# A change to a kernel

A Trainium2 kernel in raw Bass. Each change is traced through the code before it is run; then its result is given, and at the end why.

## The inputs

From the reference program:

~~~python
D_MODEL = 1024
BATCH = 1
SEQ = 512
DEPTH = 1
GRID_W = 64
CTX_LEN = 256
N_ADA = 6
DIFF_HEADS = 8
DIFF_DH = 64
Q_W = 2 * DIFF_HEADS * DIFF_DH
K_W = 2 * DIFF_HEADS * DIFF_DH
V_W = DIFF_HEADS * 2 * DIFF_DH
ATTN_OUT = V_W
Q_BLK = 128
ROPE_BASE = 10000.0
SGU_CHUNK = 128
SGU_GROUPS = 8
SGU_W = 1024
SGU_GROUP_W = SGU_W // SGU_GROUPS
Z_W = 2 * SGU_W
GATE_W = 2 * D_MODEL
IN_W = Q_W + K_W + V_W + Z_W + GATE_W
PEER_HEADS = 8
PEER_N_KEYS = 128
PEER_N_EXPERTS = PEER_N_KEYS * PEER_N_KEYS
PEER_TOPK = 16
PEER_PK_DIM = 128
PEER_Q_DIM = 2 * PEER_PK_DIM
PEER_BLK = 128
RMS_EPS = 1e-6
DEPTH_2 = 2
N_MIXERS = 2
RWKV_HEAD = 64
RWKV_HEADS = D_MODEL // RWKV_HEAD
DECAY_LORA = 64
AAA_LORA = 64
MV_LORA = 32
GATE_LORA = 160
GN_EPS = 64e-5
N_RWKV_BRANCHES = 6
ATT_HEADS = 16
QK_HEAD = 64
V_HEAD = 64
Q_LORA = 256
KV_LORA = 128
IDX_HEADS = 8
IDX_DIM = 64
TOPK_MAX = 256
Q_BLOCK = 128
DSA_IN = Q_LORA + KV_LORA + IDX_DIM + IDX_HEADS
REL_BUCKETS = 32
REL_MAX_DIST = 128
def setup_inputs(seed=0):
    out = dict(first_inputs(seed))
    for name, value in second_inputs(seed + 1).items():
        if name != "x":
            out[name + "_2"] = value
    return out
def setup_inputs(seed=0):
    import zlib
    import numpy as np
    out = dict(_drawn_inputs(seed))
    spreads = {}
    factors = {'g_pre_mix': 4.968,
     'g_post_mix': 6.045,
     'g_post_ffn': 8.0,
     'b_gate': 8.0,
     'lambda_q1': 4.087,
     'lambda_q2': 8.0,
     'lambda_k2': 3.921,
     'subln_g': 7.364,
     'sgu_ln_g': 7.849,
     'sgu_ln_b': 7.892,
     'sgu_b': 7.763,
     'rwkv_w1_2': 5.348,
     'rwkv_w2_2': 5.242,
     'rwkv_a0_2': 5.475,
     'rwkv_k_k_2': 8.0,
     'rwkv_k_a_2': 5.014,
     'rwkv_lnx_g_2': 8.0,
     'rwkv_lnx_b_2': 8.0,
     'dsa_q_norm_g_2': 8.0,
     'dsa_kv_norm_g_2': 8.0,
     'dsa_kidx_g_2': 8.0,
     'dsa_kidx_b_2': 8.0,
     'ffn_conv_b_2': 5.959}
    for name, (base, spread) in spreads.items():
        noise = np.random.default_rng([zlib.crc32(name.encode()), seed]).standard_normal(out[name].shape)
        drawn = base * np.exp(spread * noise) if base else spread * noise
        out[name] = __import__('jax').numpy.asarray(drawn.astype(out[name].dtype))
    for name, factor in factors.items():
        out[name] = (out[name] * factor).astype(out[name].dtype)
    return out
~~~

## The kernel

This version passes the check below. Parts that the changes do not touch are left out, as marked.

~~~python
from contextlib import ExitStack, contextmanager
import numpy as np
import concourse.bass as bass
from concourse import mybir
F32 = mybir.dt.float32
F32R = mybir.dt.float32r
U32 = mybir.dt.uint32
ALU = mybir.AluOpType
ACT = mybir.ActivationFunctionType
AX = mybir.AxisListType
P = 128
D = 1024
T = 512
CTX = 256
KD = D // P
TT = T // P
# ... lines 17 to 19 left out
LK = T + CTX
GATHER_BASE = {"u": 110, "v": 116}
SEM_BASE = 120
@contextmanager
def phase(nc, *names, also=()):
    with ExitStack() as ctx:
        sems = [ctx.enter_context(nc.semaphore(n, num=SEM_BASE + i)) for i, n in enumerate(names)]
        yield sems
        first = min([SEM_BASE, *(sem.num for sem in also)])
        nc.all_engine_barrier(sems_to_clear=range(first, SEM_BASE + len(names)))
def gather_semaphores(nc, ctx, table, slots):
    first = GATHER_BASE[table]
    return [ctx.enter_context(nc.semaphore(f"{table}{n}_rows_loaded", num=first + n)) for n in range(slots)]
# ... lines 33 to 42 left out
def tensors(nc, ctx):
    def sb(name, shape, dt=F32):
        return ctx.enter_context(nc.sbuf_tensor(name, shape, dt, allow_name_mangling=True))
    def ps(name, shape, dt=F32):
        return ctx.enter_context(nc.psum_tensor(name, shape, dt, allow_name_mangling=True))
    return sb, ps
# ... lines 49 to 53 left out
def modulation(nc, d, x, rstd):
    tiles = LK // P
    NB, BW = 12, W
# ... lines 57 to 61 left out
        sb, ps = tensors(nc, ctx)
# ... lines 63 to 129 left out
def split_pair(nc, ctx, name, tokens=T):
    sb, _ = tensors(nc, ctx)
# ... lines 132 to 145 left out
def premix(nc, d, x, rstd, split):
    CT = CTX // P
    tiles = CT + TT
    with phase(nc, "vec_loaded", "ident_loaded", "rows_done", "turned", "hi_done", "copied", "dve_steps") as (
            vec_loaded, ident_loaded, rows_done, turned, hi_done, copied, dve_steps), ExitStack() as ctx:
        sb, ps = tensors(nc, ctx)
# ... lines 152 to 154 left out
        ident = sb("pm_ident", [P, P])
# ... lines 156 to 188 left out
def join_rms(nc, d, x_in, y, g_post, gate_at, x_out, hT_out=None, split=None, g_pre=None, shift_at=None):
    order = [(w, i) for n in range(TT + 2) for w, i in (("y", n), ("x", n - 2)) if 0 <= i < TT and (w == "y" or g_pre)]
    place = {what: n + 1 for n, what in enumerate(order)}
    with phase(nc, "row0_loaded", "row1_loaded", "row2_loaded", "row3_loaded", "vec_loaded", "rows_done", "x_done", "turned",
# ... lines 193 to 195 left out
        sb, ps = tensors(nc, ctx)
# ... lines 197 to 202 left out
        gt = sb("jr_gt", [P, D])
# ... lines 204 to 206 left out
        ident = sb("jr_ident", [P, P])
        hT = sb("jr_hT", [P, 2, KD, P])
        acc = ps("jr_acc", [P, 2, KD, P])
        loaded = (row0_loaded, row1_loaded, row2_loaded, row3_loaded)
# ... lines 211 to 295 left out
def diff_attention(nc, d, split):
# ... lines 297 to 300 left out
    with phase(nc, "ctx_loaded", "kv_loaded", "q_loaded", "small_loaded", "turn_ready", "turned", "turn_copied",
# ... lines 302 to 308 left out
        sb, ps = tensors(nc, ctx)
# ... lines 310 to 317 left out
        ident = sb("at_ident", [P, P])
# ... lines 319 to 525 left out
def input_products(nc, d, h):
    RING, NB, G = 8, 16, 8
    U, V, GA, GS, Y = 3 * D, 4 * D, 5 * D, 6 * D, 0
    first_col = [V, V + W, U, U + W, D, D + W, 2 * D, 2 * D + W, 0, W, GA, GA + W, GS, GS + W, Y, Y + W]
    KV, Q = (4, 5, 6, 7), (8, 9)
    tiles = [6 if b in KV else 4 for b in range(NB)]
    before = [sum(tiles[:b]) for b in range(NB + 1)]
# ... lines 533 to 537 left out
    with phase(nc, "r0_loaded", "r1_loaded", "r2_loaded", "r3_loaded", "r4_loaded", "r5_loaded", "r6_loaded", "r7_loaded",
# ... lines 539 to 545 left out
        sb, ps = tensors(nc, ctx)
# ... lines 547 to 561 left out
        ident = sb("ip_ident", [P, P])
        acc = ps("ip_acc", [P, 8, W])
        gs = z[:, :, D:2 * D]
        loaded = (r0_loaded, r1_loaded, r2_loaded, r3_loaded, r4_loaded, r5_loaded, r6_loaded, r7_loaded)
# ... lines 566 to 592 left out
        with nc.Block() as block:
            @block.sync
            def _(sp):
                def load(n):
                    b, k = divmod(n, KD)
                    src = w_sgu if b >= 14 else w_in
                    if n >= RING:
                        sp.wait_ge(w_lo, n - RING + 1)
                    sp.dma_start(raw[:, n % RING], src[:, k, first_col[b]:first_col[b] + W]).then_inc(loaded[n % RING], 16)
# ... lines 602 to 620 left out
                for slot in range(RING):
                    sp.wait_ge(stored[slot], 16 * (sum(tiles[b] for b in stores) // RING))
            @block.tensor
            def _(pe):
# ... lines 625 to 640 left out
                for b in range(NB):
# ... lines 642 to 651 left out
                    if b == 5:
                        pe.wait_ge(gated, G)
# ... lines 654 to 660 left out
            def _(act):
                def hi(n):
                    act.wait_ge(loaded[n % RING], 16 * (n // RING + 1))
# ... lines 664 to 671 left out
                act.dma_start(ident[:], d["ident"]).then_inc(small_loaded, 16)
# ... lines 673 to 759 left out
def mix_and_query(nc, d, x):
    CR, QB = 16, 4
    with phase(nc, "a0_loaded", "a1_loaded", "a2_loaded", "a3_loaded", "o0_loaded", "o1_loaded", "c0_loaded", "c1_loaded", "c2_loaded",
# ... lines 763 to 771 left out
        sb, ps = tensors(nc, ctx)
# ... lines 773 to 775 left out
        gt = sb("mq_gt", [P, D])
# ... lines 777 to 781 left out
        ident = sb("mq_ident", [P, P])
        gates = sb("mq_gates", [P, 2, D])
# ... lines 784 to 815 left out
        def query_bank(b, t):
            first = C[b] + (2 if b == 0 else 1) * (t // 2)
# ... lines 818 to 824 left out
        with nc.Block() as block:
            @block.sync
            def _(sp):
# ... lines 828 to 840 left out
                def load_gates(i):
                    if i:
                        sp.wait_ge(combined, i)
                    sp.dma_start(gates[:, 0], d["ga"][tok(i), :]).then_inc(gates_loaded, 16)
                    sp.dma_start(gates[:, 1], d["gy"][tok(i), :]).then_inc(gates_loaded, 16)
# ... lines 846 to 902 left out
                for slot in range(4):
                    sp.wait_ge(q_stored[slot], 16 * QB)
# ... lines 905 to 989 left out
            def _(act):
# ... lines 991 to 1029 left out
                act.dma_start(ident[:], d["ident"]).then_inc(vec_loaded, 16)
                act.dma_start(gt[:], vec(2)).then_inc(vec_loaded, 16)
# ... lines 1032 to 1111 left out
            def _(dve):
                step = Steps(dve, dve_steps)
                def combine(i):
# ... lines 1115 to 1119 left out
                    step(dve.tensor_tensor(halves(c), pair(A[i]), halves(gates[:, 0]), ALU.mult))
                    dve.tensor_tensor(c, c, gates[:, 1], ALU.add).then_inc(rows_ready, 1)
                    dve.wait_ge(rows_ready, i + 1)
                    dve.sem_inc(combined, 1)
# ... lines 1124 to 1126 left out
                def join(i):
# ... lines 1128 to 1132 left out
                    dve.scalar_tensor_tensor(halves(r), pair(O[i]), st[:, i, 1:2], halves(gt[:]), ALU.mult,
# ... lines 1134 to 1145 left out
                step(dve.tensor_tensor(gt[:], gt[:], rows[:, 0], ALU.mult), wait=False)
# ... lines 1147 to 1163 left out
PH = 8
TK = 16
NK = 128
HK = PH * TK
SEG = 2 * PH
LOW = -3.0e38
RB = 32
ND = T - P
NR = 6
CB = 4
# ... lines 1174 to 1180 stand in the diff
    LOOPS = ND // GT // BODY
    GROUPS = BODY * LOOPS
    CAND = 112
    GATHER_AT = {22: 2, 23: 2, 24: 2, 29: 2, 34: 4, 39: 4, 44: 4, 49: 4, 53: 4, 58: 4}
    EXP_AT = (13, 25, 38, 52)
    TURN_AT = (0, 10, 21, 34)
    QUERY_AT = {2: 8, 3: 20}
    TAIL = CHOICE + GROUPS
    LATE = SLOTS
    with phase(nc, "u0_loaded", "u1_loaded", "u2_loaded", "u3_loaded", "u_hi", "u_lo", "h_done", "gelu_done",
               "h0_stored", "h1_stored", "h2_stored", "h3_stored",
               "row0_loaded", "row1_loaded", "row2_loaded", "row3_loaded", "small_loaded", "squared", "rooted",
               "turned", "turn_copied", "scores_done", "scores_copied", "searched", "maxed",
               "exp_done", "sel_ready", "sel_turned", "sel_copied", "pool_steps", "dve_steps",
               "half_hot", "a_ready", "b_ready", "bank_done", "copied", "g0_stored", "g1_stored", "picked_done", "xm_loaded", "dot_done",
               "dots_active", also=n_loaded) as (
            u0_loaded, u1_loaded, u2_loaded, u3_loaded, u_hi, u_lo, h_done, gelu_done,
            h0_stored, h1_stored, h2_stored, h3_stored,
            row0_loaded, row1_loaded, row2_loaded, row3_loaded, small_loaded, squared, rooted,
            turned, turn_copied, scores_done, scores_copied, searched, maxed,
            exp_done, sel_ready, sel_turned, sel_copied, pool_steps, dve_steps,
# ... lines 1202 to 1217 stand in the diff
            q = sb("ec_q", [P, 2, SEG, NK])
            junk = sb("ec_junk", [P, 2, NK])
            ss = sb("ec_ss", [P, TT, SEG])
            mhalf = sb("ec_mhalf", [P, SEG])
            keys = sb("ec_keys", [P, 2, NK])
            qT = sb("ec_qT", [P, SEG, P])
            s = sb("ec_s", [P, SEG, NK])
            s2 = sb("ec_s2", [P, SEG, NK])
            val = sb("ec_val", [P, SEG, TK])
# ... lines 1227 to 1233 left out
            part = sb("ec_part", [P, 4, PH, TK], U32)
            partf = sb("ec_partf", [P, 4, PH, TK])
            tot = sb("ec_tot", [P, PH])
            chosen = sb("ec_sel", [P, TT, 3, HK])
            turn = ps("ec_turn", [P, KD, P])
            sc = ps("ec_sc", [P, SEG, NK])
        with ExitStack() as own:
            sb, ps = tensors(nc, own)
            a = sb("eg_a", [P, GR, GT, NK])
# ... lines 1243 to 1248 stand in the diff
        g_stored = (g0_stored, g1_stored)
        near = [total[:, n, :] for n in range(TT)] + [more[:, n, :] for n in range(NR - TT)]
        u_in = d["uT"].rearrange("i p k j -> p i (k j)")
        h_out = d["act"].rearrange("i j t -> j i t")
        with nc.Block() as block:
            @block.sync
            def _(sp):
                q_rows = d["qp"].rearrange("(t p) (s n) -> p t s n", p=P, n=NK)
                def load_u(at, slot):
                    sp.dma_start(ut[:, slot].rearrange("p k j -> p (k j)"),
                                 u_in[:, bass.ds(at, 1), :].rearrange("p o n -> p (o n)")).then_inc(u_loaded[slot], 16)
# ... lines 1260 to 1263 left out
                def store(at, n):
                    sp.wait_ge(gelu_done, at + 1)
                    sp.dma_start(h_out[:, bass.ds(at, 1), :].rearrange("p o t -> p (o t)"), ge[:, n % SLOTS]).then_inc(
                        h_stored[n % SLOTS], 16)
                load_u(0, 0)
                sp.dma_start(row[:], d["xm"]).then_inc(xm_loaded, 16)
                sp.dma_start(q[:, 0], q_rows[:, 0]).then_inc(loaded[0], 16)
                for n in range(1, SLOTS):
                    load_u(n, n)
                sp.dma_start(q[:, 1], q_rows[:, 1]).then_inc(loaded[1], 16)
                for n in range(CHOICE):
# ... lines 1275 to 1279 left out
                    for i in range(2, TT):
                        if n == QUERY_AT[i]:
                            sp.wait_ge(squared, SEG * (i - 1))
                            sp.wait_ge(turned, 2 * (i - 1))
                            sp.dma_start(q[:, i % 2], q_rows[:, i]).then_inc(loaded[i], 16)
                with sp.Fori(0, LOOPS) as i:
                    for m in range(BODY):
                        step(i * BODY + (CHOICE + m), CHOICE + m)
                for n in range(TAIL, NK):
                    if n + SLOTS < NK:
# ... lines 1290 to 1295 stand in the diff
                    sp.wait_ge(h_stored[slot], 16 * (NK // SLOTS))
            @block.tensor
            def _(pe):
                def scores_of(at, n):
                    pe.wait_ge(u_lo, at + 1)
                    if n >= 2:
                        pe.wait_ge(gelu_done, at - 1)
                    for k in range(KD):
                        mm = product3(pe, hb[:, n % 2, 0:ND], (uh[:, n % SLOTS, k, :], ul[:, n % SLOTS, k, :]),
                                      (xh[:, k, P:T], xl[:, k, P:T]), k == 0, k == KD - 1)
                    mm.then_inc(h_done, 1)
                def turn_half(i, g):
                    if g == 0:
                        pe.wait_ge(loaded[i], 16)
                    if i or g:
                        pe.wait_ge(turn_copied, 2 * i + g)
                    for k in range(KD):
                        mm = pe.transpose(turn[:, k, :], q[:, i % 2, g * KD + k, :], ident[:])
                    mm.then_inc(turned, 1)
                def score_tile(i):
# ... lines 1316 to 1318 left out
                    for g in range(SEG):
                        mm = pe.matmul(sc[:, g, :], qT[:, g, :], keys[:, g % 2, :], start=True, stop=True)
                    mm.then_inc(scores_done, 1)
                def gates_of(group, n):
                    u, r = n % 2, n % GR
                    pe.wait_ge(a_ready, group * GP + GP)
                    pe.wait_ge(b_ready, group + 1)
                    for h in range(2):
# ... lines 1327 to 1330 left out
                        mm.then_inc(bank_done, 1)
                pe.sem_inc(bank_done, 2 * GR)
                for n in range(CHOICE):
# ... lines 1334 to 1345 left out
                    if n == CHOICE - 1:
                        pe.wait_ge(sel_ready, TT)
                        pe.wait_ge(scores_copied, 2 * TT)
                        for c in range(3):
                            for i in range(1, TT):
                                mm = pe.transpose(sc[:, 4 * c + i - 1, :], chosen[:, i, c, :], ident[:])
                            mm.then_inc(sel_turned, 1)
                with pe.Fori(0, LOOPS) as i:
# ... lines 1354 to 1359 left out
            def _(act):
                def split_u(at, n):
# ... lines 1362 to 1364 left out
                    act.activation(uh[:, n % SLOTS], ut[:, n % SLOTS], ACT.Copy).then_inc(u_hi, 1)
                def gelu(at, n):
                    act.wait_ge(h_done, at + 1)
                    if n >= SLOTS:
                        act.wait_ge(h_stored[n % SLOTS], at * (16 // SLOTS) - n % SLOTS * (16 // SLOTS))
                    act.activation(ge[:, n % SLOTS, :], hb[:, n % 2, 0:ND], ACT.Gelu).then_inc(gelu_done, 1)
                def square(i):
                    act.wait_ge(loaded[i], 16)
# ... lines 1373 to 1392 left out
                def scale_hot(group, m):
                    act.wait_ge(half_hot, group + 1)
                    for t in range(GP):
                        at = bass.ds(group * GT + t, 1)
                        act.activation(a[:, m % GR, t, :], a[:, m % GR, t, :], ACT.Copy, scale=sel[:, 2, at]).then_inc(a_ready, 1)
                def copy_gates(i, m):
# ... lines 1399 to 1402 left out
                    for h in range(2):
                        act.wait_ge(bank_done, group * 2 + (h + 1 + 2 * GR))
                        first = m % 4 * GT + h * (GT // 2)
                        act.activation(rows[:, first:first + GT // 2, :], acc[:, m % 2, h], ACT.Copy).then_inc(copied, 1)
                    if m % 4 == 3:
                        act.wait_ge(copied, i * (2 * BODY) + (2 * m + 6))
                        act.dma_start(d["G"][bass.ds(i * 2 + m // 4, 1)].rearrange("o j i t -> j (o i) t"),
                                      gates[:, m // 4]).then_inc(g_stored[m // 4], 16)
# ... lines 1411 to 1417 left out
                act.dma_start(ident[:], d["ident"]).then_inc(small_loaded, 16)
                act.dma_start(keys[:], d["keysT"]).then_inc(small_loaded, 16)
                act.dma_start(iota[:], d["iota"]).then_inc(small_loaded, 16)
# ... lines 1421 to 1446 left out
                act.sem_inc(copied, 4)
                act.sem_inc(g0_stored, 16)
                act.sem_inc(g1_stored, 16)
# ... lines 1450 to 1460 left out
                act.wait_ge(dot_done, HK)
                act.activation(dots[:], dots[:], ACT.Gelu).then_inc(dots_active, 1)
                act.wait_ge(g0_stored, 16 * (LOOPS + 1))
                act.wait_ge(g1_stored, 16 * (LOOPS + 1))
            @block.gpsimd
            def _(pool):
# ... lines 1467 to 1476 left out
                def gather(n):
                    if n >= NR:
                        pool.wait_ge(dot_done, n - NR + 1)
                    pool.indirect_dma_start(near[n % NR], None, d["peer_u"],
                                            bass.IndirectOffsetOnAxis(ap=picked[:, n:n + 1], axis=0)).then_inc(n_loaded[n % NR], 16)
# ... lines 1482 to 1499 left out
            def _(dve):
                step = Steps(dve, dve_steps)
                def top16(rows, n, values, indices, rest):
                    for g in range(n):
                        step(dve.max(values[:, g, 0:8], rows(g)), wait=False)
                    step.wait()
                    for g in range(n):
                        step(dve.max_index(indices[:, g, 0:8], values[:, g, 0:8], rows(g)), wait=False)
                        step(dve.match_replace(rest(g), values[:, g, 0:8], rows(g), LOW), wait=False)
                    step.wait()
                    for g in range(n):
                        step(dve.max(values[:, g, 8:16], rest(g)), wait=False)
                    step.wait()
                    for g in range(n):
                        step(dve.max_index(indices[:, g, 8:16], values[:, g, 8:16], rest(g)), wait=False)
                    step.wait()
                def dot(n):
                    dve.wait_ge(n_loaded[n % NR], 16 * (n // NR + 1))
                    dve.tensor_tensor_reduce(near[n % NR], near[n % NR], row[:], 1.0, 0.0, ALU.mult, ALU.add,
                                             dots[:, n:n + 1]).then_inc(dot_done, 1)
# ... lines 1520 to 1530 left out
                def hot_left(g):
                    u, first = g % GR, g * GT
                    dve.wait_ge(bank_done, 2 * g + 2)
# ... lines 1534 to 1539 left out
                def hot_right(g):
                    u, first = g % GR, g * GT
# ... lines 1542 to 1546 left out
                def finish(i):
# ... lines 1548 to 1552 left out
                    if i == 0:
                        step(dve.scalar_tensor_tensor(chosen[:, 0, 2, :], chosen[:, 0, 0, :], float(NK), chosen[:, 0, 1, :],
                                                      ALU.mult, ALU.add))
                        dve.tensor_copy(picked[:], chosen[:, 0, 2, :]).then_inc(picked_done, 1)
                    dve.sem_inc(sel_ready, 1)
                dve.wait_ge(small_loaded, 48)
                dve.wait_ge(xm_loaded, 16)
                for i in range(TT):
                    dve.wait_ge(scores_copied, 2 * i + 2)
                    top16(lambda g: s[:, g, :], SEG, val, idx, lambda g: s2[:, g, :])
                    dve.sem_inc(searched, 1)
# ... lines 1564 to 1584 left out
                    for c, (by, op) in enumerate(((4, ALU.logical_shift_right), (2, ALU.logical_shift_right), (15, ALU.bitwise_and),
# ... lines 1586 to 1592 left out
                    for c in range(2):
                        step(dve.tensor_tensor(hot[:, c], partf[:, c].unsqueeze(3).to_broadcast([P, PH, TK, TK]),
                                               iota[:, 0:TK].unsqueeze(1).unsqueeze(1).to_broadcast([P, PH, TK, TK]),
# ... lines 1596 to 1617 left out
                for m in range(GROUPS):
                    if m + 2 < GROUPS:
                        hot_left(m + 2)
                    lo(CHOICE + m + SLOTS)
                    dots_of(1)
                    if m + 2 < GROUPS:
                        hot_right(m + 2)
                    if m % 4 == 0:
                        dots_of(1)
                for n in range(TAIL, NK):
                    if n + SLOTS < NK:
                        lo(n + SLOTS)
                    dots_of(2)
# ... lines 1631 to 1638 stand in the diff
    OB = (TT - 1) * HALVES
    with phase(nc, "e0_loaded", "e1_loaded", "v0_loaded", "v1_loaded", "v_hi", "v_lo", "gated", "act_hi", "act_lo", "key_done",
               "out_done", "evicted", "summed", also=n_loaded) as (
# ... lines 1642 to 1671 stand in the diff
                        sp.wait_ge(v_lo, i * BODY + (u + 1) * GI)
                        load(i * BODY + (BODY + u * GI), u)
            @block.tensor
            def _(pe):
                def body(at, first, last):
                    for m in range(BODY):
                        pe.wait_ge(act_lo, at + (m + 1))
                        pe.wait_ge(v_lo, at + (m + 1))
                        r = m % RING
                        for n in range(OB):
                            t, half = divmod(n, HALVES)
                            tok, cols = slice(t * P, (t + 1) * P), slice(half * W, (half + 1) * W)
                            mm = product3(pe, ob[:, n, :], (ah[:, r, tok], al[:, r, tok]), (vh[:, r, cols], vl[:, r, cols]),
                                          first and m == 0, last and m == BODY - 1)
# ... lines 1686 to 1690 left out
                with pe.Fori(1, NK // BODY - 1) as i:
                    body(i * BODY, False, False)
                body(NK - BODY, False, True)
            @block.scalar
            def _(act):
                def body(at, loads, first):
                    for m in range(BODY):
                        r = m % RING
                        if not first or m >= RING:
                            act.wait_ge(key_done, at + (m - RING + 1))
                        if m % GI == 0:
                            act.wait_ge(v_loaded[m // GI], loads)
                        act.activation(vh[:, r], vt[:, m // GI, m % GI], ACT.Copy).then_inc(v_hi, 1)
# ... lines 1704 to 1706 left out
                with act.Fori(1, NK // BODY) as i:
                    body(i * BODY, i * 16 + 16, False)
                for t in range(TT - 1):
                    act.wait_ge(out_done, 2 * t + 2)
                    act.activation(total[:, t + 1, W:D], ob[:, 2 * t + 1, :], ACT.Copy).then_inc(evicted, 1)
            @block.gpsimd
            def _(pool):
                for n in range(HK):
                    if n >= RING:
                        pool.wait_ge(summed, n - RING + 2)
                    pool.indirect_dma_start(near[:, n % RING], None, d["peer_v"],
                                            bass.IndirectOffsetOnAxis(ap=picked[:, n:n + 1], axis=0)).then_inc(n_loaded[n % RING], 16)
            @block.vector
            def _(dve):
                def body(at, loads, first):
                    for m in range(BODY):
                        r, u, c = m % RING, m // GI, m % GI
                        if c == 0:
                            dve.wait_ge(e_loaded[u], loads)
                        if not first or m >= RING:
                            dve.wait_ge(act_lo, at + (m - RING + 1))
                        dve.tensor_tensor(ag[:, r].rearrange("p (r t) -> p r t", t=RB),
                                          ge[:, u, c, :].rearrange("p (r t) -> p r t", t=RB), gt[:, u, :, c, :],
                                          ALU.mult).then_inc(gated, 1)
                        dve.wait_ge(v_hi, at + (m + 1))
                        dve.tensor_tensor(vl[:, r], vt[:, u, c], vh[:, r].bitcast(F32), ALU.subtract).then_inc(v_lo, 1)
                        dve.wait_ge(act_hi, at + (m + 1))
                        dve.tensor_tensor(al[:, r], ag[:, r], ah[:, r].bitcast(F32), ALU.subtract).then_inc(act_lo, 1)
                        dve.wait_ge(n_loaded[r], loads + (16 * (m // RING) - 16))
# ... lines 1736 to 1738 left out
                dve.memset(total[:, 0, :], 0.0).then_inc(summed, 1)
# ... lines 1740 to 1742 left out
                for t in range(TT - 1):
                    dve.wait_ge(out_done, 2 * t + 1)
                    dve.tensor_copy(total[:, t + 1, 0:W], ob[:, 2 * t, :]).then_inc(evicted, 1)
def projected_ffn(nc, d, x, w, n, x_in, x_out, xT_out):
    ALPHA = 4.0 ** 0.25
    w_up, conv_w, conv_b, w_down = d["w_up"][n], d["conv_w"][n], d["conv_b"][n], d["w_down"][n]
    C = w_down.shape[0] // P
    DB = C // 2
    LAST = C - 6
    RING = 4
# ... lines 1753 to 1756 left out
    with phase(nc, "p0_loaded", "p1_loaded", "p2_loaded", "p3_loaded", "p_hi", "p_lo", "rows_loaded", "vec_loaded", "tile_done",
# ... lines 1758 to 1766 left out
        sb, ps = tensors(nc, ctx)
# ... lines 1768 to 1771 left out
        ident = sb("pf_ident", [P, P])
# ... lines 1773 to 1797 left out
        def slot(b):
# ... lines 1799 to 1813 left out
        with nc.Block() as block:
            @block.sync
            def _(sp):
# ... lines 1817 to 1829 left out
                with sp.Fori(1, DB) as i:
                    for u in range(2):
                        sp.wait_ge(w_lo, i * 2 + u - 1)
                        for s in range(2):
                            sp.dma_start(raw[:, u, s].rearrange("p (k j) -> p k j", k=KD),
                                         wv[:, :, bass.ds(i * (2 * P) + (s * C * P + u * P), P)]).then_inc(w_loaded[u], 16)
# ... lines 1836 to 1854 left out
            def _(pe):
# ... lines 1856 to 1861 left out
                def turn_rows(i, ready, done):
                    pe.wait_ge(ready, i + 1)
# ... lines 1864 to 1932 left out
            def _(act):
# ... lines 1934 to 1939 left out
                act.dma_start(ident[:], d["ident"]).then_inc(vec_loaded, 16)
# ... lines 1941 to 1966 left out
                for b in range(2, DB):
# ... lines 1968 to 1972 left out
                    act.activation(slot(b)[0], raw[:, b % 2], ACT.Copy).then_inc(w_hi, 1)
# ... lines 1974 to 1980 left out
            def _(pool):
# ... lines 1982 to 1985 left out
                def root(j, i, ready, done):
                    pool.wait_ge(ready, i + 1)
# ... lines 1988 to 2003 left out
            def _(dve):
# ... lines 2005 to 2037 left out
                dve.sem_inc(conv_done, 4)
                dve.sem_inc(h_done, 2)
# ... lines 2040 to 2063 left out
RC = 64
NC_ = T // RC
LOG_DECAY = -float(np.exp(-0.5))
def rwkv_inputs(nc, d):
# ... lines 2068 to 2070 left out
    with phase(nc, "x_loaded", "low_loaded", "small_loaded", "w0_loaded", "w1_loaded", "mixed", "low_done", "low_ready",
# ... lines 2072 to 2076 left out
        sb, ps = tensors(nc, ctx)
# ... lines 2078 to 2099 left out
        with nc.Block() as block:
            @block.sync
            def _(sp):
                def load(i, u):
                    at = bass.ds(i * (2 * P) + u * P, P)
                    for j in range(3):
                        sp.dma_start(wt[:, u, j], d["w_rkv"][j].rearrange("(k p) n -> p k n", p=P)[:, :, at]).then_inc(
                            w_loaded[u], 16)
                    sp.dma_start(wu[0:64, u, 0], d["w2"][:, at]).then_inc(w_loaded[u], 16)
                    sp.dma_start(wu[0:64, u, 1], d["a2"][:, at]).then_inc(w_loaded[u], 16)
                    sp.dma_start(wu[:, u, 2], d["g2"][0:P, at]).then_inc(w_loaded[u], 16)
                    sp.dma_start(wu[0:32, u, 3], d["g2"][P:160, at]).then_inc(w_loaded[u], 16)
                def rows(name, n):
                    return name.rearrange("(q p) t -> p q t", p=P)[:, bass.ds(n, 1), :].rearrange("p o t -> p (o t)")
                def store(i, u):
                    n = i * 2 + u
                    sp.wait_ge(out_ready, n + 1)
                    sp.dma_start(d["arbk"][bass.ds(n, 1)].rearrange("o p c t -> p (o c) t"), arbk[:, u]).then_inc(stored[u], 16)
# ... lines 2118 to 2141 left out
            def _(pe):
# ... lines 2143 to 2155 left out
                with pe.Fori(0, KD // 2) as i:
                    for u in range(2):
                        n = i * 2 + u
                        pe.wait_ge(w_loaded[u], i * (16 * LOADS) + 16 * LOADS)
                        for j, what in enumerate(ORDER):
# ... lines 2161 to 2170 left out
                            mm.then_inc(bank_done, 1)
# ... lines 2172 to 2178 left out
            def _(act):
                act.sem_inc(stored0, 16 * STORES)
                act.sem_inc(stored1, 16 * STORES)
                act.sem_inc(copied, 6)
                act.sem_inc(rooted, 1)
                low_funcs = (ACT.Tanh, ACT.Copy, ACT.Sigmoid, ACT.Sigmoid)
                for slot, (bank, rank) in enumerate(((0, 64), (1, 64), (0, 128), (1, 32))):
                    act.wait_ge(low_done, slot + 1)
                    act.activation(mid[0:rank, slot, :], two[0:rank, bank, :], low_funcs[slot]).then_inc(low_ready, 1)
                act.wait_ge(small_loaded, 64)
                act.wait_ge(mixed, 6 * KD)
                with act.Fori(0, KD // 2) as i:
                    for u in range(2):
# ... lines 2192 to 2195 left out
                        for j, what in enumerate(ORDER):
                            act.wait_ge(bank_done, i * 12 + (6 * u + j + 1))
# ... lines 2198 to 2215 left out
            def _(dve):
                dve.sem_inc(slot_used, 2)
                dve.sem_inc(nrm_used, 1)
# ... lines 2219 to 2236 left out
                with dve.Fori(0, KD // 2) as i:
                    for u in range(2):
# ... lines 2239 to 2249 left out
                        def ready(what):
# ... lines 2251 to 2275 left out
                        dve.sem_inc(nrm_used, 1)
# ... lines 2277 to 2288 left out
def rwkv_chunks(nc, d, gt, hs, pc, r_all, y_all):
    LEVELS = 5
    B, K_, V_ = 0, 1, 2
    SLOTS = 4
    with phase(nc, "small_loaded", "slot0_loaded", "slot1_loaded", "slot2_loaded", "slot3_loaded", "ba_done", "ba_masked",
# ... lines 2294 to 2300 left out
        sb, ps = tensors(nc, ctx)
# ... lines 2302 to 2317 left out
        loaded = (slot0_loaded, slot1_loaded, slot2_loaded, slot3_loaded)
# ... lines 2319 to 2332 left out
        with nc.Block() as block:
            @block.sync
            def _(sp):
                src = d["arbk"].rearrange("q p c t -> p q c t")
                v_src = d["vg"][0].rearrange("(q p) t -> p q t", p=P)
                def load(n):
                    s = n % SLOTS
                    sp.dma_start(ar[:, s], src[:, n, 0:2, :]).then_inc(loaded[s], 16)
                    sp.dma_start(bk[:, s], src[:, n, 2:4, :]).then_inc(loaded[s], 16)
                    sp.dma_start(vT[:, s], v_src[:, n, :]).then_inc(loaded[s], 16)
# ... lines 2343 to 2624 left out
def rwkv_scan(nc, d, gt, hs, pc, r, y, split):
    HQ = KD // 2
    with phase(nc, "mean_loaded", "late_loaded", "y_done", "y_added", "s_done", "s_ready", "mu_done", "centred",
# ... lines 2628 to 2631 left out
        sb, ps = tensors(nc, ctx)
# ... lines 2633 to 2650 left out
        with nc.Block() as block:
            @block.tensor
            def _(pe):
                def next_state(e):
                    for half in range(2):
                        pe.wait_ge(s_ready, 2 * (e - 1) + half + 1)
                        own = slice(half * HQ, (half + 1) * HQ)
# ... lines 2658 to 2735 left out
            def _(dve):
                def decayed(e, half, src):
                    own = slice(half * HQ, (half + 1) * HQ)
# ... lines 2739 to 2773 left out
def rwkv_recurrence(nc, d, r, y, split):
    with ExitStack() as ctx:
        sb, _ = tensors(nc, ctx)
        gt = sb("rr_gt", [P, KD, NC_, RC])
# ... lines 2778 to 2788 left out
def sparse_projections(nc, d, o):
    M = 640
    with phase(nc, "bias_loaded", "bias_done", "bias_copied", "bias_stored", "x_loaded", "w_loaded", "vec_loaded", "h_done", "h_copied", "summed", "rooted", "rows_done",
# ... lines 2792 to 2794 left out
        sb, ps = tensors(nc, ctx)
# ... lines 2796 to 2802 left out
        ident = sb("sp_ident", [P, P])
# ... lines 2804 to 2828 left out
        with nc.Block() as block:
            @block.sync
            def _(sp):
# ... lines 2832 to 2836 left out
                sp.dma_start(ident[:], d["ident"]).then_inc(vec_loaded, 16)
# ... lines 2838 to 2845 left out
            def _(pe):
# ... lines 2847 to 2865 left out
                for n, (parts, _) in enumerate(outs):
# ... lines 2867 to 2870 left out
                    mm.then_inc(bank_done, 1)
            @block.scalar
            def _(act):
# ... lines 2874 to 2881 left out
                for n in range(0, len(outs), 2):
                    act.wait_ge(bank_done, n + 1)
# ... lines 2884 to 2893 left out
            def _(dve):
# ... lines 2895 to 2899 left out
                for i in range(TT):
# ... lines 2901 to 2918 left out
                    dve.sem_inc(rows_done, 1)
                for n in range(1, len(outs), 2):
                    dve.wait_ge(bank_done, n + 1)
                    dve.tensor_copy(outs[n][1], op[:, n % 4, :]).then_inc(dve_copied, 1)
def choose_keys(nc, d, o):
    tiles = range(1, TT)
    with phase(nc, "s_done", "relu_done", "scored", "causal", "chain", "masked", "cleared", "all_done") as (
            s_done, relu_done, scored, causal, chain, masked, cleared, all_done), ExitStack() as ctx:
        sb, ps = tensors(nc, ctx)
# ... lines 2928 to 2932 left out
        with nc.Block() as block:
            @block.tensor
            def _(pe):
                for n, (i, h) in enumerate(order):
                    if n >= 4:
                        pe.wait_ge(relu_done, n - 3)
                    rows, keys = slice(64 * (h % 2), 64 * (h % 2) + 64), (i + 1) * P
# ... lines 2940 to 2942 left out
            def _(act):
                for n, (i, h) in enumerate(order):
                    keys = (i + 1) * P
# ... lines 2946 to 2948 left out
                    act.activation(r[:, n % 2, 0:keys], sp_[:, n % 4, 0:keys], ACT.Relu).then_inc(relu_done, 1)
            @block.gpsimd
            def _(pool):
                pool.memset(o["am"][:, 0, :], 0.0).then_inc(cleared, 1)
                pool.wait_ge(cleared, 1)
                first = o["am"][:, 0, 0:P]
# ... lines 2955 to 2962 left out
            def _(dve):
                for n, (i, h) in enumerate(order):
                    keys = (i + 1) * P
# ... lines 2966 to 2986 left out
def sparse_attention(nc, d, o, split):
# ... lines 2988 to 2993 left out
    with phase(nc, "bias_loaded", "ident_loaded", "bias_ready", "s_done", "logits_done", "max_done", "exp_done",
# ... lines 2995 to 2998 left out
        sb, ps = tensors(nc, ctx)
        tb = sb("sa_tb", [P, AH, T])
        ident = sb("sa_ident", [P, P])
# ... lines 3002 to 3012 left out
        with nc.Block() as block:
            @block.sync
            def _(sp):
                sp.dma_start(ident[:], d["ident"]).then_inc(ident_loaded, 16)
# ... lines 3017 to 3066 left out
            def _(dve):
# ... lines 3068 to 3074 left out
                for n in range(N + PV + 1):
                    if n < N:
                        keys = (job(n)[1] + 1) * P
# ... lines 3078 to 3081 left out
                        dve.scalar_tensor_tensor(lg[:, n % SL, 0:keys], sp_[:, n % 4, 0:keys], SCALE,
                                                 bm[:, n % 2, 0:keys], ALU.mult, ALU.add).then_inc(logits_done, 1)
# ... lines 3084 to 3093 left out
            def _(act):
                for n in range(N + TURN):
                    if n >= TURN:
                        m = n - TURN
                        keys = (job(m)[1] + 1) * P
# ... lines 3099 to 3101 left out
                        act.activation(eT[:, m % SL, 0:keys], tp[:, m % 2, 0:keys], ACT.Copy).then_inc(p_copied, 1)
                    if n < N:
                        keys = (job(n)[1] + 1) * P
# ... lines 3105 to 3107 left out
                        act.activation(e[:, n % SL, 0:keys], lg[:, n % SL, 0:keys], ACT.Exp, bias=st[:, n, 0:1],
# ... lines 3109 to 3112 left out
def sparse_block(nc, d, split):
    with ExitStack() as ctx:
        sb, _ = tensors(nc, ctx)
# ... lines 3116 to 3121 left out
def whole_block(nc, d):
    with ExitStack() as ctx:
        h = split_pair(nc, ctx, "wb_h", LK)
        with ExitStack() as inner:
            sb, _ = tensors(nc, inner)
            rows, rstd = sb("wb_rows", [P, LK // P, D]), sb("wb_rstd", [P, LK // P])
            modulation(nc, d, rows, rstd)
            premix(nc, d, rows, rstd, h)
        input_products(nc, d, h)
    with ExitStack() as ctx:
        x = split_pair(nc, ctx, "wb_x")
        diff_attention(nc, d, x)
# ... lines 3134 to 3141 stand in the diff
        with ExitStack() as own:
            sb, _ = tensors(nc, own)
            r, y = sb("wb_r", [P, KD, T]), sb("wb_y", [P, KD, T])
        x = split_pair(nc, ctx, "wb_x3")
        rwkv_recurrence(nc, d, r, y, x)
        projected_ffn(nc, d, x, d["w_o"], 0, "x2", "x4", "x4T")
    with ExitStack() as ctx:
        x = split_pair(nc, ctx, "wb_x5")
        sparse_block(nc, d, x)
        projected_ffn(nc, d, x, d["dsa_w_o"], 1, "x4", "out", None)
SCRATCH = {
    "mod": (1, 8 * D), "q": (T, D), "kv": (LK, 2 * D), "ga": (T, D), "gy": (T, D), "x1": (T, D), "xm": (P, D), "qp": (T, SEG * NK), "G": (ND // RB, NK, NK, RB), "act": (NK, P, ND), "x2": (T, D),
# ... lines 3154 to 3156 left out
def constants():
    f = np.float32
    c = {"ident": np.eye(P, dtype=f), "iota": np.tile(np.arange(P, dtype=f), (P, 1))}
# ... lines 3160 to 3178 left out
def lay_out(a):
    def cols(v):
        return v.reshape(KD, P).T
    out = {
# ... lines 3183 to 3188 left out
        "uT": a["peer_u"][0].reshape(NK, NK, KD, P).transpose(0, 3, 2, 1), "peer_u": a["peer_u"][0], "peer_v": a["peer_v"][0],
# ... lines 3190 to 3223 left out
~~~

## The check

Each version is built for the chip and then run in the instruction-level simulator with its race detector on. The run must end, and the outputs must be finite and agree with the reference within bounds. A version can fail by a data race, a semaphore race, a deadlock, NaN or inf, wrong values, a read of memory that it has not written, or a refusal by the build. The simulator fills memory that was never written with NaN and refuses most reads of bytes that still belong to an earlier tile. The race detector takes semaphore waits and drains, with what follows from them, as order. Queue order serves between TensorE's matmuls and transposes, except in the row-tile case below; on another engine it does not order a compute instruction's write after an earlier compute instruction's read, whatever the distance. It also counts as data races, when nothing orders them, two engines on one PSUM bank and 32-partition quadrant, reads included; two matmuls from different row tiles of one tiling mode into one bank and quadrant; and two Pool instructions in which different Q7 cores both read or both write the same 16 partitions, the cores being counted from each operand's start partition. A wait on an engine's compute instruction covers its earlier compute instructions. Most reads of SBUF or PSUM bytes last written under another tensor's name are refused, padding included.

## Change 1, to the kernel above

~~~diff
--- before.py
+++ after.py
@@ -1174,7 +1174,19 @@
 GT = 8
 GR = 4
 GP = GT - 1
-def expert_scores(nc, d, x, total, picked, weight, n_loaded):
+GI = 4
+HOLD = 20736
+FIRST_BASE = 100
+def first_keys(nc, ctx):
+    sb, _ = tensors(nc, ctx)
+    return (sb("es_v", [P, 2, GI, D]), sb("es_ge", [P, 2, GI, ND]), sb("es_g", [P, 2, ND // RB, GI, RB]))
+def load_keys(sp, d, tiles, first, u, loaded):
+    keys = bass.ds(first, GI)
+    v, e, g = tiles
+    sp.dma_start(e[:, u], d["act"].rearrange("i j t -> j i t")[:, keys, :]).then_inc(loaded[0], 16)
+    sp.dma_start(g[:, u], d["G"].rearrange("r j i t -> j r i t")[:, :, keys, :]).then_inc(loaded[1], 16)
+    sp.dma_start(v[:, u], d["peer_v"].rearrange("(i j) n -> j i n", j=NK)[:, keys, :]).then_inc(loaded[2], 16)
+def expert_scores(nc, d, x, total, picked, weight, n_loaded, first):
     SLOTS = 4
     CHOICE = 60
     BODY = 8
@@ -1202,16 +1214,6 @@
             half_hot, a_ready, b_ready, bank_done, copied, g0_stored, g1_stored, picked_done, xm_loaded, dot_done, dots_active), ExitStack() as ctx:
         sb, ps = tensors(nc, ctx)
         xh, xl = x
-        ut = sb("ex_u", [P, SLOTS, KD, NK])
-        uh = sb("ex_uh", [P, SLOTS, KD, NK], F32R)
-        ul = sb("ex_ul", [P, SLOTS, KD, NK], F32R)
-        ge = sb("ex_ge", [P, SLOTS, ND])
-        sel = sb("ex_sel", [P, 3, ND])
-        ident = sb("ec_ident", [P, P])
-        iota = sb("ec_iota", [P, NK])
-        row = sb("ex_row", [P, D])
-        more = sb("ex_near", [P, NR - TT, D])
-        dots = sb("ex_dots", [P, HK])
         hb = ps("ex_hb", [P, 2, T])
         with ExitStack() as own:
             sb, ps = tensors(nc, own)
@@ -1243,6 +1245,20 @@
             b = sb("eg_b", [P, GR, GT, NK])
             gates = sb("eg_gates", [P, 2, NK, RB])
             acc = ps("eg_acc", [P, 2, 2, GT // 2, NK])
+        with ExitStack() as own:
+            first_v, first_e, first_g = first_keys(nc, own)
+        sb, ps = tensors(nc, ctx)
+        hold = sb("ex_hold", [P, HOLD])
+        ut = sb("ex_u", [P, SLOTS, KD, NK])
+        uh = sb("ex_uh", [P, SLOTS, KD, NK], F32R)
+        ul = sb("ex_ul", [P, SLOTS, KD, NK], F32R)
+        ge = sb("ex_ge", [P, SLOTS, ND])
+        sel = sb("ex_sel", [P, 3, ND])
+        ident = sb("ec_ident", [P, P])
+        iota = sb("ec_iota", [P, NK])
+        row = sb("ex_row", [P, D])
+        more = sb("ex_near", [P, NR - TT, D])
+        dots = sb("ex_dots", [P, HK])
         loaded = (row0_loaded, row1_loaded, row2_loaded, row3_loaded)
         u_loaded = (u0_loaded, u1_loaded, u2_loaded, u3_loaded)
         h_stored = (h0_stored, h1_stored, h2_stored, h3_stored)
@@ -1290,6 +1306,13 @@
                         step(n, n)
                     else:
                         store(n - LATE, n - LATE)
+                    if n + SLOTS == NK:
+                        sp.wait_ge(bank_done, 2 * (GROUPS + GR))
+                        sp.wait_ge(g0_stored, 16 * (LOOPS + 1))
+                        sp.wait_ge(g1_stored, 16 * (LOOPS + 1))
+                        for slot in range(SLOTS):
+                            sp.wait_ge(h_stored[slot], 16)
+                        load_keys(sp, d, (first_v, first_e, first_g), 0, 0, (first[0], first[0], first[1]))
                 for n in range(NK - LATE, NK):
                     store(n, n)
                 for slot in range(SLOTS):
@@ -1631,8 +1654,7 @@
                 assert dotted == HK
                 dve.wait_ge(dots_active, 1)
                 dve.tensor_tensor(weight[:], weight[:], dots[:], ALU.mult)
-def expert_sums(nc, d, total, picked, weight, n_loaded):
-    GI = 4
+def expert_sums(nc, d, total, picked, weight, n_loaded, ready):
     BODY = 2 * GI
     RING = 4
     HALVES = D // W
@@ -1642,30 +1664,25 @@
             e0_loaded, e1_loaded, v0_loaded, v1_loaded, v_hi, v_lo, gated, act_hi, act_lo, key_done, out_done,
             evicted, summed), ExitStack() as ctx:
         sb, ps = tensors(nc, ctx)
-        vt = sb("es_v", [P, 2, GI, D])
+        vt, ge, gt = first_keys(nc, ctx)
         vh = sb("es_vh", [P, RING, D], F32R)
         vl = sb("es_vl", [P, RING, D], F32R)
-        ge = sb("es_ge", [P, 2, GI, ND])
-        gt = sb("es_g", [P, 2, ND // RB, GI, RB])
         ag = sb("es_gated", [P, RING, ND])
         ah = sb("es_ah", [P, RING, ND], F32R)
         al = sb("es_al", [P, RING, ND], F32R)
         near = sb("es_near", [P, RING, D])
         ob = ps("es_ob", [P, OB, W])
         e_loaded, v_loaded = (e0_loaded, e1_loaded), (v0_loaded, v1_loaded)
-        v_in = d["peer_v"].rearrange("(i j) n -> j i n", j=NK)
-        e_in = d["act"].rearrange("i j t -> j i t")
-        g_in = d["G"].rearrange("r j i t -> j r i t")
         with nc.Block() as block:
             @block.sync
             def _(sp):
                 def load(first, u):
-                    keys = bass.ds(first, GI)
-                    sp.dma_start(ge[:, u], e_in[:, keys, :]).then_inc(e_loaded[u], 16)
-                    sp.dma_start(gt[:, u], g_in[:, :, keys, :]).then_inc(e_loaded[u], 16)
-                    sp.dma_start(vt[:, u], v_in[:, keys, :]).then_inc(v_loaded[u], 16)
-                load(0, 0)
+                    load_keys(sp, d, (vt, ge, gt), first, u, (e_loaded[u], e_loaded[u], v_loaded[u]))
                 load(GI, 1)
+                sp.wait_ge(ready[0], 32)
+                sp.sem_inc(e_loaded[0], 32)
+                sp.wait_ge(ready[1], 16)
+                sp.sem_inc(v_loaded[0], 16)
                 with sp.Fori(0, NK // BODY - 1) as i:
                     for u in range(2):
                         sp.wait_ge(gated, i * BODY + (u + 1) * GI)
@@ -3134,8 +3151,9 @@
         mix_and_query(nc, d, x)
         sb, _ = tensors(nc, ctx)
         total, picked, weight = sb("wb_po", [P, TT, D]), sb("wb_picked", [P, HK], U32), sb("wb_weight", [P, HK])
-        expert_scores(nc, d, x, total, picked, weight, gather_semaphores(nc, ctx, "u", NR))
-        expert_sums(nc, d, total, picked, weight, gather_semaphores(nc, ctx, "v", TT))
+        first = [ctx.enter_context(nc.semaphore(f"first_{n}_loaded", num=FIRST_BASE + i)) for i, n in enumerate(("gates", "values"))]
+        expert_scores(nc, d, x, total, picked, weight, gather_semaphores(nc, ctx, "u", NR), first)
+        expert_sums(nc, d, total, picked, weight, gather_semaphores(nc, ctx, "v", TT), first)
         join_rms(nc, d, "x1", total[:].rearrange("p t (u w) -> p t u w", u=2), "g_post_ffn", 5, "x2", hT_out="x2T")
     rwkv_inputs(nc, d)
     with ExitStack() as ctx:
~~~

### Trace

1. Hunks in order.
 - New GI=4, HOLD=20736, FIRST_BASE=100, `first_keys` (tensors es_v, es_ge, es_g) and `load_keys` (three DMAs). `expert_scores` gains `first`.
 - The persistent ex_ and ec_ident/ec_iota tensors leave the head of the allocation.
 - They return after the two `own` scopes, behind a third `own` scope holding `first_keys` and a tensor ex_hold.
 - The sync queue gets waits on bank_done, g0/g1_stored and h_stored, then one `load_keys`.
 - `expert_sums` calls `first_keys` again, drops `load(0, 0)`, waits on `ready` and adds 32 and 16 to e_loaded[0] and v_loaded[0].
 - `whole_block` makes two semaphores, 100 and 101.

2. Addresses. Let B be the SBUF stack top on entry to `expert_scores`, after total, picked and weight. hb and acc are PSUM. The scopes now start at B. es_v is 2·4·1024·4 = 32768 bytes, es_ge is 2·4·384·4 = 12288, and es_g is 2·12·4·32·4 = 12288, so they end at B+57344. In `expert_sums`, `vt, ge, gt = first_keys(nc, ctx)` is the first SBUF allocation. Only semaphores are made between the calls, so B is the same and the addresses agree.

3. Do the persistent tensors collide with the scopes? hold is 20736·4 = 82944 bytes. The eg scope is a 16384 + b 16384 + gates 32768 = 65536, which fits. The ec scope's printed tensors are q 16384, junk 1024, ss 256, mhalf 64, keys 1024, qT, s and s2 24576, val 1024, part and partf 4096, tot 32, chosen 6144: 54624. Lines 1227 to 1233 are left out, so 28320 bytes remain for them and no overlap can be shown.

4. Space: ut, uh and ul 49152, ge 6144, sel 4608, ident and iota 1024, row 4096, more 8192, dots 512: 73728. With hold this is 156672; with total 16384, picked and weight 1024 it is 174080. The split pair, at two [P, 8, 512] fp32 tensors if its unseen lines keep that form, gives 206848. The Trainium skill's SBUF page puts the usable size near 208 KiB, so about 6,000 bytes remain. No refusal is visible.

5. When is the early load issued? SLOTS=4 and NK=128, so `n + SLOTS == NK` holds at n=124. TAIL = 60+48 = 108, so n=124 lies in the tail loop. It happens once.

6. Does the load overwrite live a or b? es_v[:, 0] covers B to B+16384, which is a. PE reads a and b in `gates_of`, two bank_done increments per group. The head start is 2·GR = 8 and GROUPS = 8·6 = 48, so the last value is 96+8 = 104. `sp.wait_ge(bank_done, 2 * (GROUPS + GR))` asks for 104, the final value. The matmuls complete in order, and their inputs wait on a_ready and b_ready. That closes a and b.

7. Does it overwrite live gates? es_ge and es_g lie from B+32768 to B+57344, inside gates. The readers are G stores, one per half and trip: six trips plus the initial 16 give 112 on each semaphore. The waits are `16 * (LOOPS + 1)` = 112. ACT's writes to gates precede the stores through `copied`. The same waits make G complete for keys 0 to 3 in every r. Earlier ec users of these bytes were already ordered before a, b and gates replaced them, and the loads come after those.

8. Is act ready? Keys 0 to 3 are stores 0 to 3, one per slot. h_stored[slot] ≥ 16 is the first store of each slot. The second store follows gelu(at+4), which waits for the first: at=4, slot 0 gives 4·4−0 = 16. So 16 can be met only by the first store. The DRAM read is ordered.

9. Semaphores 100 and 101. `phase` clears from min(120, also numbers): 110 in one, 116 in the other. 100 and 101 survive the barrier. first[0] gets the e and g loads, 32 in all; first[1] gets 16. `ready[0] ≥ 32` and `ready[1] ≥ 16` are full counts, and SP's sem_inc comes after them. DVE's first wait on e_loaded[0] and ACT's on v_loaded[0] inherit that order. The next load into slot 0 comes after gated and v_lo reach 4, hence after those waits. `load(GI, 1)` writes slot 1 only, disjoint from the flights into slot 0. No deadlock or race: the bank_done, G and h_stored producers do not need SP loads beyond those already issued, since load 127 precedes this point if `step`-style order holds; the first stores and all groups end at keys before 108.

10. Who writes slot 0's bytes, and under which name? Writer: `first_v, first_e, first_g = first_keys(nc, own)` in `expert_scores`, the first creation of es_v, es_ge and es_g. Reader: a second creation in `expert_sums`, with the same strings. `sb` passes `allow_name_mangling=True`. The passing code calls `projected_ffn` twice and creates pf_ident in each call after the first has been freed, so the flag is what allows a repeated string: the later tensor gets an altered name. The second es_v is then a different tensor at the same address, not the handle the DMA wrote through.

11. Follow the first read. In `expert_sums`, slot 0 is no longer loaded through the new handle, since `load(0, 0)` is gone and only `load(GI, 1)` writes slot 1. ACT then executes `act.activation(vh[:, r], vt[:, m // GI, m % GI], ACT.Copy)` at m=0, reading vt[:, 0, 0], whose bytes were last written under the first es_v. DVE's gated product reads ge[:, 0, 0] and gt[:, 0, :, 0] the same way. The check refuses most reads of bytes last written under another tensor's name. Does any write under the new name come in between? The first `load(i * BODY + (BODY + u * GI), u)` with u=0 waits for gated and v_lo at 4, after those reads. None does.

12. Other operands: the DMA shapes equal those of the removed loads, and all writers are HWDGE on SP without casts. The data itself would be right, so values are not at stake.

13. Weighing. Order, counts and addresses hold in the printed lines. The fault that remains is the second creation of the key tensors: their slot 0 is read with no write under their own names. It would appear on every schedule, at the first read in `expert_sums`. The doubt is how mangling names a tensor whose predecessor was freed; were the name kept, the version should pass. The forecast is a refused read of another tensor's bytes.

Verdict before the run: it reads memory that it has not written, or goes out of bounds (chance of passing: 36 in 100).

### Result

The version read memory that it had not written, or went out of bounds.

~~~text
RuntimeError: Attempt to read data for sbuf tensor es_ge_14031 (id: 121) accessed memory that's potentially conflicting with
  - es_ge_7316 (line 45, 
~~~

## Trying a fix

Steps 10 and 11 found this fault. The reader is `es_ge_14031`, id 121, made in `expert_sums`; the bytes belong to `es_ge_7316`, made in `expert_scores`. The printed message is cut after line 45. A repair that keeps the early load as the only write of slot 0 must supply one set of handles, for `es_v` and `es_g` as well.

~~~diff
--- before.py
+++ after.py
@@ -1187,5 +1187,5 @@
     sp.dma_start(g[:, u], d["G"].rearrange("r j i t -> j r i t")[:, :, keys, :]).then_inc(loaded[1], 16)
     sp.dma_start(v[:, u], d["peer_v"].rearrange("(i j) n -> j i n", j=NK)[:, keys, :]).then_inc(loaded[2], 16)
-def expert_scores(nc, d, x, total, picked, weight, n_loaded, first):
+def expert_scores(nc, d, x, total, picked, weight, n_loaded, first, early):
     SLOTS = 4
     CHOICE = 60
@@ -1246,6 +1246,5 @@
             gates = sb("eg_gates", [P, 2, NK, RB])
             acc = ps("eg_acc", [P, 2, 2, GT // 2, NK])
-        with ExitStack() as own:
-            first_v, first_e, first_g = first_keys(nc, own)
+        first_v, first_e, first_g = early
         sb, ps = tensors(nc, ctx)
         hold = sb("ex_hold", [P, HOLD])
@@ -1655,5 +1654,5 @@
                 dve.wait_ge(dots_active, 1)
                 dve.tensor_tensor(weight[:], weight[:], dots[:], ALU.mult)
-def expert_sums(nc, d, total, picked, weight, n_loaded, ready):
+def expert_sums(nc, d, total, picked, weight, n_loaded, ready, early):
     BODY = 2 * GI
     RING = 4
@@ -1665,5 +1664,6 @@
             evicted, summed), ExitStack() as ctx:
         sb, ps = tensors(nc, ctx)
-        vt, ge, gt = first_keys(nc, ctx)
+        vt, ge, gt = early
+        early_hold = sb("es_hold", [P, 2 * GI * (D + 2 * ND)])
         vh = sb("es_vh", [P, RING, D], F32R)
         vl = sb("es_vl", [P, RING, D], F32R)
@@ -3153,6 +3153,8 @@
         total, picked, weight = sb("wb_po", [P, TT, D]), sb("wb_picked", [P, HK], U32), sb("wb_weight", [P, HK])
         first = [ctx.enter_context(nc.semaphore(f"first_{n}_loaded", num=FIRST_BASE + i)) for i, n in enumerate(("gates", "values"))]
-        expert_scores(nc, d, x, total, picked, weight, gather_semaphores(nc, ctx, "u", NR), first)
-        expert_sums(nc, d, total, picked, weight, gather_semaphores(nc, ctx, "v", TT), first)
+        with ExitStack() as own:
+            early = first_keys(nc, own)
+        expert_scores(nc, d, x, total, picked, weight, gather_semaphores(nc, ctx, "u", NR), first, early)
+        expert_sums(nc, d, total, picked, weight, gather_semaphores(nc, ctx, "v", TT), first, early)
         join_rms(nc, d, "x1", total[:].rearrange("p t (u w) -> p t u w", u=2), "g_post_ffn", 5, "x2", hT_out="x2T")
     rwkv_inputs(nc, d)
~~~

The early DMAs and every later reader now use the same three handles. They are made at the same stack top and released, as the scoped tensors are, and `es_hold` reserves 8 * (1024 + 768) * 4 = 57344 bytes over them, so neither address nor space total changes. Semaphore counts stay. The remaining risk is a hidden race in the early load, or an overlap through the left-out ec tensors; the trace's ordering steps weigh against the first. Chance of passing: 84 in 100.

The patched version passed the check.

The run confirms that one set of handles for load and reads passes the check; it was not run on a chip. Addresses, DMAs and waits stay as in the failing version, so by the code the program does the same work and only the name check falls quiet. Nothing of the change is given up: the early load stays. The reservation `es_hold` was not tested alone.

## Why change 1 failed

The rule comes from the check: most reads of bytes last written under another tensor's name are refused. Before the change, `load(0, 0)` filled slot 0 inside `expert_sums` through the same tensors that ACT and DVE then read.

The early load itself is ordered: SP waits for `ready` at 32 and 16, full counts, which the Trainium skill's DMA page treats as all data landed. A chip has no tensor names, so by the code only the checker objects (not run on a chip).

The trace in hindsight. The forecast was right for the right cause. Steps 10 and 11 decided it. The recount agrees: 57344 bytes of key tensors, 54624 printed in the ec scope, 206848 in all, 104 for `bank_done`, 112 for the G stores, n=124.

Step 11 lists the ACT read of `vt` before the DVE reads; the message names `es_ge`, one of those it also lists. Step 3's remainder, step 4's split pair, step 7's remark on earlier ec users and step 9's "`step`-style order" rested on left-out lines. Step 13's doubt about mangling is settled: the two names differ. The patched version keeps the same waits and placement, so those closures stand in the simulator.

To carry over. For each read, check that the bytes were last written through the tensor object that reads them. A buffer that is created again does not satisfy this check by an equal address and an equal name string, as with a prefetch moved into an earlier function; its bytes must first be written through the new object, or writer and reader must share one.
